# A change to a kernel

A Trainium2 kernel in Tile. Each change is traced through the code before it is run; then its result is given, and at the end why.

## The inputs

From the reference program:

~~~python
D_MODEL = 1024
BATCH = 1
SEQ = 256
DEPTH = 2
N_MEM = 256
D_MIX = D_MODEL
CONV_HEADS = 4
CONV_DIM = D_MIX // 4
CONV_WIDTH = 3
REC_HEADS = 4
REC_DIM = D_MIX // 2
REC_HEAD_DIM = REC_DIM // REC_HEADS
REC_EXPAND = 128
REC_FDIM = REC_HEADS * REC_EXPAND
CHUNK = 64
POOL_DIM = D_MIX - CONV_DIM - REC_DIM
POOL_WINDOWS = (2, 4, 8, 16)
POOL_GROUP = POOL_DIM // len(POOL_WINDOWS)
D_IN = 3 * CONV_DIM + 2 * REC_FDIM + 2 * REC_DIM + POOL_DIM
CA_HEADS = 4
CA_HEAD_DIM = D_MODEL // CA_HEADS
D_FF = 2816
ALPHA = (2.0 * DEPTH) ** 0.25
BETA = (8.0 * DEPTH) ** -0.25
LN_EPS = 1e-5
RMS_EPS = 1e-6
HEAD_DIM = 64
ROPE_THETA = 10000.0
EPS = 1e-6
Q_BLOCK = 128
A_HEADS = 4
MOBA_BLOCK = 256
MOBA_TOPK = 3
B_HEADS = 8
B_KV_HEADS = 2
WINDOW = 128
C_HEADS = 4
C_HALF = HEAD_DIM // 2
N_BRANCH = 3
CONV_W = 3
A_W = A_HEADS * HEAD_DIM
B_QW = B_HEADS * HEAD_DIM
B_KVW = B_KV_HEADS * HEAD_DIM
C_W = C_HEADS * HEAD_DIM
IN_COLS = sum(IN_SIZES)
_drawn_inputs = setup_inputs
def setup_inputs(seed=0):
    out = dict(first_inputs(seed))
    for name, value in second_inputs(seed + 1).items():
        if name != "x":
            out[name + "_2"] = value
    return out
def setup_inputs(seed=0):
    import zlib
    import numpy as np
    out = dict(_drawn_inputs(seed))
    spreads = {}
    factors = {'rec_norm_g': 8.0,
     'pool_scale': 8.0,
     'attn_norm_2': 2.759,
     'qn_a_2': 8.0,
     'kn_a_2': 8.0,
     'qn_b_2': 8.0,
     'kn_b_2': 8.0,
     'sinks_2': 5.985,
     'qn_c_2': 6.21,
     'kn_c_2': 5.924,
     'lam_k1_2': 6.246,
     'subln_2': 4.83,
     'mlp_norm_2': 3.692,
     'conv_b_2': 6.39}
    for name, (base, spread) in spreads.items():
        noise = np.random.default_rng([zlib.crc32(name.encode()), seed]).standard_normal(out[name].shape)
        drawn = base * np.exp(spread * noise) if base else spread * noise
        out[name] = __import__('jax').numpy.asarray(drawn.astype(out[name].dtype))
    for name, factor in factors.items():
        out[name] = (out[name] * factor).astype(out[name].dtype)
    return out
~~~

## The kernel

This version passes the check below. Parts that the changes do not touch are left out, as marked.

~~~python
from contextlib import ExitStack
import numpy as np
import concourse.bass as bass
import concourse.tile as tile
from concourse import mybir
from concourse.masks import make_identity
F32 = mybir.dt.float32
F32R = mybir.dt.float32r
U8 = mybir.dt.uint8
AF = mybir.ActivationFunctionType
OP = mybir.AluOpType
AX = mybir.AxisListType
PSUM = bass.MemoryType.PSUM
D = 1024
DEPTH = 2
DFF = 2816
NC_FF = DFF // 256
# ... lines 18 to 22 left out
MIX_ORDER = (0, 1, 6, 7, 2, 3, 4, 5)
def _slabs(w, kts=None):
    k, n = w.shape
    kts = list(range(k // 128)) if kts is None else list(kts)
# ... lines 27 to 41 left out
    return np.concatenate(out, axis=0)
# ... lines 43 to 51 left out
def _pack(i):
# ... lines 53 to 124 left out
    def rope(dim):
        inv = 1.0 / (f(10000.0) ** (np.arange(0, dim, 2, dtype=f) / f(dim)))
        ang = np.arange(256, dtype=f)[:, None] * inv.astype(f)[None, :]
        c, s = np.cos(ang).astype(f), np.sin(ang).astype(f)
        return np.concatenate([c, c], axis=1), np.concatenate([-s, s], axis=1)
    c64, s64 = rope(64)
# ... lines 131 to 155 stand in the diff
        self.big = ctx.enter_context(tc.tile_pool(name="big", bufs=self.SLOTS))
        self.mid = ctx.enter_context(tc.tile_pool(name="mid", bufs=8))
        self.acc = ctx.enter_context(tc.tile_pool(name="acc", bufs=4, space=PSUM))
# ... lines 159 to 165 stand in the diff
        self.uses = {}
        self.nload = 0
        self.nprep = 0
# ... lines 169 to 174 stand in the diff
        return self.mid.tile([128, 256], dtype, tag="m", name=name)
# ... lines 176 to 254 stand in the diff
            cell = {}
            def out(c=c, cell=cell):
                if "p" not in cell:
                    cell["p"] = self.bank(self.acc, "lin")
                return cell["p"]
            half = len(kts) // 2
            for s in range(2):
                units = []
                for j in range(half):
                    k = s * half + j
                    b = blocks[c * (len(kts) // 2) + k // 2]
# ... lines 266 to 272 stand in the diff
        for j in range(n):
# ... lines 274 to 296 left out
    def setup(self):
        nc, ins, sm = self.nc, self.ins, self.small
        self.h = [None, None]
        self.xt = [None, None]
        for hf in range(2):
# ... lines 302 to 307 left out
        def const(key, shape, dtype=F32):
            t = sm.tile(shape, dtype, name=key)
# ... lines 310 to 319 stand in the diff
        self.nc.gpsimd.dma_start(lv[:, :768], ins["levels"])
# ... lines 321 to 355 left out
    def layer_norm(self, hf, banks, scale, gb, to_x=True, tail=None):
# ... lines 357 to 369 left out
        self.rsqrt(ve, 1)
# ... lines 371 to 383 stand in the diff
        if tail is not None:
            yield from tail(hf)
    def hidden(self, hf, ps, hts):
        nc = self.nc
# ... lines 388 to 394 stand in the diff
        hts.append(ht)
    def ffn_phase(self, hidden, finish):
        nf = NC_FF
# ... lines 398 to 402 left out
        blocks = {}
# ... lines 404 to 406 left out
        for hf in range(2):
# ... lines 408 to 415 left out
            for kind, c in order:
                bl = blocks[kind, c]
                if kind == "G":
# ... lines 419 to 423 left out
                    for s in range(2):
                        units = []
                        for j in range(4):
                            k = 4 * s + j
# ... lines 428 to 441 stand in the diff
                        for n in range(2):
                            units.append((bl[j], 512 * n, 512,
# ... lines 444 to 464 stand in the diff
        zfq, vg, zc, self.mix, self.rec = [None] * 2, [None] * 2, [None] * 2, [None] * 2, [None] * 2
        self.va, self.ka, self.pua, self.uta = None, None, None, None
        chains = {}
        def done(hf):
            def f(c, ps):
# ... lines 470 to 484 left out
                else:
                    nc.vector.tensor_tensor(zc[hf][:, 512:768], zc[hf][:, 256:512], ps[:, 0:256], OP.mult)
                    nc.scalar.activation(zc[hf][:, 768:1024], ps[:, 256:512], AF.Copy)
                    chains["c", hf] = self.spawn(self.conv_pool(hf, l, zc))
            return f
# ... lines 490 to 496 stand in the diff
        def done_out(hf):
            def f(c, ps):
                banks[hf].append(ps)
# ... lines 500 to 510 stand in the diff
    def new_mix(self, hf):
        if self.mix[hf] is None:
            self.mix[hf] = self.new_xt("mix")
        return self.mix[hf]
    def scores(self, hf, l, zfq):
# ... lines 516 to 522 stand in the diff
            nc.scalar.activation(ft[:, :512], tp, AF.Copy)
# ... lines 524 to 537 left out
                nc.tensor.matmul(out[:, 128 * j:128 * j + 128], k[:, j, :], q[:, j, :], start=True, stop=True)
# ... lines 539 to 553 stand in the diff
            nb = 64 // m
# ... lines 555 to 564 left out
            if m < 64:
# ... lines 566 to 571 stand in the diff
                for b in range(nb):
                    s0, t0 = 2 * m * b, 2 * m * b + m
# ... lines 574 to 592 stand in the diff
        for j in range(4):
            s = slice(128 * j, 128 * j + 128)
            nc.tensor.matmul(ps[:, s], S[:, j, :], vg[hf][:, s], start=True, stop=(hf == 0))
            if hf == 1:
                nc.tensor.matmul(ps[:, s], r["X"][:, j, :], vg[0][:, s], start=False, stop=True)
        on = self.b4("on")
# ... lines 599 to 604 left out
        for j in range(4):
# ... lines 606 to 612 stand in the diff
            kt = 2 + j
            self.split_scaled(mix[kt // 4], kt % 4, tp[:, 128 * j:128 * j + 128], self.cols1[l][:, 8 + j:9 + j])
    def conv_pool(self, hf, l, zcs):
# ... lines 616 to 622 stand in the diff
        ut = self.tiny([128, 2, 130], "ut")
# ... lines 624 to 627 left out
        self.uta = ut
# ... lines 629 to 635 left out
# ... lines 636 to 642 stand in the diff
# ... lines 643 to 646 left out
            else:
# ... lines 648 to 650 left out
# ... lines 651 to 657 stand in the diff
            for e in range(2):
                g = 2 * j + e
# ... lines 660 to 666 stand in the diff
        tok = []
        for mh in range(2):
            mm = self.b4("mem")
# ... lines 670 to 684 stand in the diff
            nc.scalar.activation(self.kT[c][:, :, 128 * mh:128 * mh + 128],
                                 tp.rearrange("p (a s) -> p a s", a=4), AF.Copy)
        def done_k(mh):
# ... lines 688 to 694 stand in the diff
                if c == 0:
                    self.v[mh] = self.b4("v")
                nc.scalar.activation(self.v[mh][:, 512 * c:512 * c + 512], ps, AF.Copy)
# ... lines 698 to 716 stand in the diff
# ... lines 717 to 723 left out
            for e in range(2):
                s = slice(256 * e, 256 * e + 256)
                nc.scalar.activation(p[:, s], ps[:, s], AF.Exp, bias=mx[:, 2 + e:3 + e], scale=1.0 / 16,
                                     accum_out=mx[:, 4 + e:5 + e])
            nc.vector.reciprocal(mx[:, 4:6], mx[:, 4:6])
# ... lines 729 to 739 stand in the diff
# ... lines 740 to 748 left out
        def done_q(hf):
            def f(c, ps):
                qt = self.b4("qt")
                nc.scalar.activation(qt[:, :512], ps, AF.Copy)
                ch[hf, c] = self.spawn(attend(hf, c, qt))
            return f
# ... lines 755 to 760 stand in the diff
        def done_o(hf):
            def f(c, ps):
                banks[hf].append(ps)
# ... lines 764 to 774 stand in the diff
        self.rope = []
        for hf in range(2):
# ... lines 777 to 779 left out
        self.cols2 = []
        for l in range(DEPTH):
            t = self.small.tile([128, 17], F32, name=f"cols2{l}")
            nc.gpsimd.dma_start(t, ins["cols2"][l])
            self.cols2.append(t)
    def consts2_layer(self, l):
        nc, ins = self.nc, self.ins
        self.conv2 = self.tiny([128, NC_FF * 16], "conv2", bufs=1)
        nc.gpsimd.dma_start(self.conv2, ins["conv2"][l])
        rows = self.tiny([128, 776], "rows2", bufs=1)
        src = ins["rows2"]
# ... lines 791 to 793 left out
        for hf in range(2):
# ... lines 795 to 817 left out
    def rms(self, hf, cols):
        nc = self.nc
        x = self.h[hf]
        xn = self.b4("xn")
        ss = self.tiny([128, 1], "xss")
        nc.scalar.activation(xn, x, AF.Square, accum_out=ss)
# ... lines 824 to 834 stand in the diff
                self.split_scaled(self.xt[hf][j], i, tp[:, 128 * i:128 * i + 128], cols[:, k:k + 1])
    def residual(self, hf, banks, cols):
# ... lines 837 to 860 left out
        for (h0, h1, tb) in tabs:
# ... lines 862 to 869 left out
    def mixer2(self, l):
# ... lines 871 to 875 left out
        ch = {}
        def tab(kind, hf, qk):
            return self.tab[kind, hf][:, :, qk, :]
        def qk_chain(hf, ps, nh, w, tabs, key, kb=False):
# ... lines 880 to 886 stand in the diff
                self.qk2[hf][tl] = self.b4("qkT")
            dst = self.qk2[hf][tl][:, o0:o0 + n]
            nc.scalar.activation(dst, tp[:, :n], AF.Copy)
# ... lines 890 to 918 left out
        for hf in range(2):
# ... lines 920 to 927 left out
            units = [(b2[k // 4], 256 * (k % 4), 256, lambda k=k, xf=xf: xf(k), out, k == 0, k == 7)
                     for k in range(8)]
            segs.append(Seg(units, None, lambda cell=cell, d=d: d(4, cell.pop("p"))))
# ... lines 931 to 946 stand in the diff
            yf = self.xget(lambda hf=hf: self.yt[hf])
            for n in range(2):
# ... lines 949 to 953 left out
                def part(brs, n=n, hf=hf, cell=cell):
                    g = self.gate[hf]
                    s = slice(512 * n, 512 * n + 512)
                    if self.mg[hf] is None:
                        self.mg[hf] = self.b4("mg")
                    mg = self.mg[hf]
                    for br in brs:
                        ps = cell.pop(br)
                        if br == 1:
                            nc.vector.tensor_tensor(mg[:, s], ps, g[1][:, s], OP.mult)
                        else:
                            nc.vector.tensor_tensor(g[br][:, s], ps, g[br][:, s], OP.mult)
# ... lines 966 to 982 stand in the diff
            def f(c, ps):
                banks[hf].append(ps)
                if c == 1:
# ... lines 986 to 998 stand in the diff
        nk = 128 * (hf + 1)
        ps = self.bank(self.wps, "as")
# ... lines 1001 to 1013 left out
    def pv(self, hf, p3, n, w, vcol):
        nc = self.nc
        nk = hf + 1
        tiles = [(i, kh) for i in range(n) for kh in range(nk)]
        pT = self.b4("pT")
        for g in range(0, len(tiles), 4):
# ... lines 1020 to 1033 stand in the diff
            self.split(yt[kt0 // 4], kt0 % 4, tp[:, 0:128 * n], n)
# ... lines 1035 to 1063 left out
    def attn_a(self, hf, ch):
        yield from self.wait(ch, [("qa", 0), ("qa", hf)])
# ... lines 1066 to 1068 left out
        on = self.k1("aon")
# ... lines 1070 to 1076 stand in the diff
    def attn_b(self, hf, ch):
        yield from self.wait(ch, [("kb", 0), ("kb", hf), ("qb", hf), ("a", hf)])
# ... lines 1079 to 1081 left out
        on = self.b4("bon")[:, :512]
        n = 4 if hf == 0 else 2
        for t0 in range(0, 4, n):
# ... lines 1085 to 1091 stand in the diff
    def attn_c(self, hf, ch):
        nc = self.nc
        yield from self.wait(ch, [("qc", 0), ("qc", hf), ("b", hf)])
# ... lines 1095 to 1097 left out
        on = self.k1("con")
        for h in range(4):
            p3 = self.group_scores(hf, [(32 * h, 32, 128 * t, 256 + 128 * t) for t in range(2)], q, ks, False)
            pv, sm = self.softmax_group(p3, 2, nk, 32 ** -0.5)
# ... lines 1102 to 1108 stand in the diff
        sq = self.k1("csq").rearrange("p (h d) -> p h d", h=4)
        ss = self.tiny([128, 4], "css")
# ... lines 1111 to 1116 left out
    def mlp(self, l, last):
        nc = self.nc
        edge = {}
        cv = self.conv2.rearrange("p (c j k) -> p c j k", c=NC_FF, j=4)
# ... lines 1121 to 1127 stand in the diff
            w = cv[:, c]
            for j in range(4):
                nc.scalar.activation(y[:, j, :], t4[:, j, :], AF.Identity, bias=w[:, j, 3:4], scale=w[:, j, 2:3])
            for j in range(4):
                for k, s in ((1, 1), (0, 2)):
                    nc.vector.scalar_tensor_tensor(y[:, j, s:], t4[:, j, :128 - s], w[:, j, k:k + 1], y[:, j, s:],
                                                   OP.mult, OP.add)
            if hf == 0:
                e = self.tiny([128, 4, 2], "edge", bufs=6)
                nc.vector.tensor_copy(e, t4[:, :, 126:128])
                edge[c] = e
            else:
                e = edge.pop(c)
                x = self.tiny([128, 4, 3], "edgx", bufs=2)
                nc.vector.tensor_tensor(x[:, :, 0:2], e, w[:, :, 0:1].to_broadcast([128, 4, 2]), OP.mult)
# ... lines 1143 to 1187 stand in the diff
def kernel(**inputs):
    import concourse.bacc as _bacc
    from concourse.bass_utils import run_bass_kernel_spmd as _run
    arrays = _pack({k: np.asarray(v) for k, v in inputs.items()})
    nc = _bacc.Bacc("TRN2", target_bir_lowering=False, num_devices=1)
    ins = {k: nc.dram_tensor(f"in_{k}_dram", a.shape, mybir.dt.from_np(a.dtype), kind="ExternalInput").ap()
           for k, a in arrays.items()}
# ... lines 1195 to 1199 left out
~~~

## The check

Each version is built for the chip and then run in the instruction-level simulator with its race detector on. The run must end, and the outputs must be finite and agree with the reference within bounds. A version can fail by a data race, a semaphore race, a deadlock, NaN or inf, wrong values, a read of memory that it has not written, or a refusal by the build. The simulator fills memory that was never written with NaN and refuses most reads of bytes that still belong to an earlier tile. Tile gives a tile its slot at its first write; tiles of one tag take their slots in the order in which the code first writes them, while other ready work may be reordered; a deadlock over slots is found when the kernel is built. The race detector takes semaphore waits and drains, with what follows from them, as order. Queue order serves between TensorE's matmuls and transposes, except in the row-tile case below; on another engine it does not order a compute instruction's write after an earlier compute instruction's read, whatever the distance. It also counts as data races, when nothing orders them, two engines on one PSUM bank and 32-partition quadrant, reads included; two matmuls from different row tiles of one tiling mode into one bank and quadrant; and two Pool instructions in which different Q7 cores both read or both write the same 16 partitions, the cores being counted from each operand's start partition. A wait on an engine's compute instruction covers its earlier compute instructions. Most reads of SBUF or PSUM bytes last written under another tensor's name are refused, padding included.

## Change 1, to the kernel above

~~~diff
--- before.py
+++ after.py
@@ -131,25 +131,57 @@
     c32, s32 = rope(32)
     a["rope"] = np.concatenate([c64, s64, c32, s32], axis=1).reshape(2, 128, 192)
     return {k: np.ascontiguousarray(v) for k, v in a.items()}
+class At(float):
+    pass
 class Chain:
-    def __init__(self, gen, ready):
-        self.gen, self.ready, self.done = gen, ready, False
-    def step(self, now):
+    def __init__(self, kern, gen):
+        self.k, self.gen, self.ready, self.done = kern, gen, kern.t, False
+    def step(self):
+        k = self.k
+        outer, k.mark = k.mark, k.t
         try:
             d = next(self.gen)
-            self.ready = max(now, self.ready) + (d or 0.0)
         except StopIteration:
-            self.done = True
+            d, self.done = None, True
+        if d is None or self.done:
+            self.ready = max(k.mark, k.t)
+        elif isinstance(d, At):
+            self.ready = max(d, k.t)
+        elif isinstance(d, float):
+            self.ready = k.t + d
+        else:
+            self.ready = max(k.t, k.when[d.tensor.name])
+        k.mark = outer
 class Seg:
-    def __init__(self, units, pre=None, post=None):
-        self.units, self.pre, self.post = units, pre, post
+    def __init__(self, units, deps=None, post=None):
+        self.units, self.deps, self.post = units, deps, post
+class Engine:
+    def __init__(self, kern, key, eng):
+        self.k, self.key, self.eng = kern, key, eng
+    def __getattr__(self, name):
+        fn = getattr(self.eng, name)
+        def call(*args, **kw):
+            r = fn(*args, **kw)
+            self.k.issued(self.key, name, [a for a in list(args) + list(kw.values()) if hasattr(a, "tensor")],
+                          kw.get("accum_out") is not None)
+            return r
+        return call
+class Engines:
+    def __init__(self, kern, nc):
+        self.tensor = Engine(kern, "pe", nc.tensor)
+        self.scalar = Engine(kern, "act", nc.scalar)
+        self.vector = Engine(kern, "dve", nc.vector)
+        self.gpsimd = Engine(kern, "pool", nc.gpsimd)
+        self.sync = Engine(kern, "sp", nc.sync)
 class Kernel:
     LAG = 3
-    UNIT = 0.65
     RAW = 4
     SLOTS = 40
+    LATENCY = {"pe": 0.25, "act": 0.25, "dve": 0.2, "pool": 0.25}
     def __init__(self, ctx, tc, ins, out, nblocks, debug=None):
-        self.tc, self.nc, self.ins, self.out = tc, tc.nc, ins, out
+        self.tc, self.ins, self.out = tc, ins, out
+        self.raw_nc = tc.nc
+        self.nc = Engines(self, tc.nc)
         self.debug = debug
         self.nblocks = nblocks
         self.small = ctx.enter_context(tc.tile_pool(name="small", bufs=1))
@@ -159,7 +191,12 @@
         self.wps = ctx.enter_context(tc.tile_pool(name="wps", bufs=2, space=PSUM))
         self.tps = ctx.enter_context(tc.tile_pool(name="tps", bufs=2, space=PSUM))
         ctx.enter_context(tc.manual_schedule())
-        self.t = 0.0
+        self.mark = 0.0
+        self.free = dict.fromkeys(("pe", "act", "dve", "pool", "sp", "dma"), 0.0)
+        self.when = {}
+        self.read = {}
+        self.psum = {}
+        self.banks = {}
         self.chains = []
         self.raw = {}
         self.blk = {}
@@ -169,6 +206,10 @@
         self.live = 0
         self.ring = 12
         self.nblk = 0
+        self.used = 0
+        self.half = ([], [])
+        self.pos = [0, 0]
+        self.todo = None
     def b4(self, name, dtype=F32):
         return self.big.tile([128, 1024], dtype, tag="b", name=name)
     def k1(self, name, dtype=F32):
@@ -176,79 +217,183 @@
     def tiny(self, shape, name, bufs=2, dtype=F32):
         return self.small.tile(shape, dtype, tag=name, name=name, bufs=bufs)
     def bank(self, pool, name):
-        return pool.tile([128, 512], F32, tag="p", name=name)
+        t = pool.tile([128, 512], F32, tag="p", name=name)
+        used = self.banks.setdefault(id(pool), [])
+        n = 4 if pool is self.acc else 2
+        self.psum[t.tensor.name] = self.when[t.tensor.name] = \
+            self.psum[used[-n]] if len(used) >= n else 0.0
+        used.append(t.tensor.name)
+        return t
+    @property
+    def t(self):
+        return self.free["pe"]
+    @t.setter
+    def t(self, v):
+        self.free["pe"] = v
+    def issued(self, key, name, aps, accum):
+        names = [a.tensor.name for a in aps]
+        start = self.free[key]
+        if name == "dma_start":
+            start = max(self.free["dma"], self.t, self.when.get(names[1], 0.0))
+            size = 4e-6 * float(np.prod(aps[0].shape))
+            self.free["dma"] = start + size / 0.33
+            end = start + 2.0 + size / 0.33
+            self.when[names[0]] = end
+            return
+        for n in names:
+            start = max(start, self.when.get(n, 0.0))
+        start = max(start, self.read.get(names[0], 0.0))
+        size = max(int(np.prod(a.shape[1:])) for a in aps)
+        ptr = sum(1 for a in aps[1:] if int(np.prod(a.shape[1:])) == 1) if size > 1 else 0
+        if key == "pe":
+            n = int(np.prod(aps[2].shape[1:])) if name == "matmul" else 256
+            if name == "matmul" and aps[1].dtype == F32:
+                n *= 4
+            dur = 0.0026 + n / 2400.0
+        elif key == "act":
+            dur = (size + 80) / 1200.0 + 0.093 * (ptr + accum)
+        elif key == "dve":
+            fast = name in ("tensor_scalar", "tensor_copy") and names[1] not in self.psum
+            cyc = size * (0.5 if fast else 8.0 if name == "reciprocal" else 1.0)
+            dur = (cyc + 68 + 62 * ptr) / 960.0
+        else:
+            dur = 0.7
+        end = start + dur
+        self.free[key] = end
+        for n in names[1:]:
+            self.read[n] = max(end, self.read.get(n, 0.0))
+        end += self.LATENCY[key]
+        self.when[names[0]] = max(end, self.when.get(names[0], 0.0))
+        for n in names:
+            if n in self.psum:
+                self.psum[n] = max(self.psum[n], end)
+        self.mark = max(self.mark, end)
     def load_more(self):
         while self.nload < min(self.nblocks, self.nprep + self.RAW):
             n = self.nload
             self.raw[n] = self.b4("raw")
             self.nc.sync.dma_start(self.raw[n], self.ins["w_stream"][n])
             self.nload += 1
+    def prep_one(self):
+        nc = self.nc
+        n = self.nprep
+        self.load_more()
+        hi, lo = self.b4("wh", F32R), self.b4("wl", F32R)
+        raw = self.raw.pop(n)
+        for e in ("act", "dve"):
+            self.free[e] = max(self.free[e], self.t - 1.0)
+        mark = self.mark
+        nc.scalar.activation(hi, raw, AF.Copy)
+        nc.vector.tensor_tensor(lo, raw, hi.bitcast(F32), OP.subtract)
+        self.mark = mark
+        self.blk[n] = (hi, lo)
+        self.nprep += 1
+        self.live += 1
+        self.load_more()
     def prep_more(self):
-        nc = self.nc
         while self.nprep < self.nblocks and self.live < self.ring:
-            n = self.nprep
-            self.load_more()
-            hi, lo = self.b4("wh", F32R), self.b4("wl", F32R)
-            raw = self.raw.pop(n)
-            nc.scalar.activation(hi, raw, AF.Copy)
-            nc.vector.tensor_tensor(lo, raw, hi.bitcast(F32), OP.subtract)
-            self.blk[n] = (hi, lo)
-            self.nprep += 1
-            self.live += 1
-            self.load_more()
+            spare = self.nprep - self.used
+            if spare >= 3 and self.free["dve"] > self.t + 0.3:
+                break
+            self.prep_one()
     def take(self, k):
         b = list(range(self.nblk, self.nblk + k))
         self.nblk += k
         return b
-    def spawn(self, gen, delay=0.0):
-        c = Chain(gen, self.t + delay)
+    def spawn(self, gen):
+        c = Chain(self, gen)
         self.chains.append(c)
         return c
     def pump(self):
-        for c in list(self.chains):
-            while not c.done and c.ready <= self.t:
-                c.step(self.t)
-            if c.done and c in self.chains:
-                self.chains.remove(c)
-    def need(self, c):
-        while c is not None and not c.done:
-            self.t = max(self.t, c.ready)
-            self.pump()
-    def run(self, seg):
-        nc = self.nc
-        if seg.pre:
-            seg.pre()
+        again = True
+        while again:
+            again = False
+            for c in list(self.chains):
+                while not c.done and c.ready <= self.t:
+                    c.step()
+                    again = True
+                if c.done and c in self.chains:
+                    self.chains.remove(c)
+        self.prep_more()
+    def idle(self, until=None):
+        nxt = [c.ready for c in self.chains]
+        if until is not None:
+            nxt.append(until)
+        assert nxt, "nothing left to wait for"
+        self.t = max(self.t + 0.01, min(nxt))
+        self.pump()
+    def finish(self, c):
+        while not c.done:
+            self.idle()
+    def run(self, hf, seg):
+        nc = self.nc
         last = {}
         for i, u in enumerate(seg.units):
             last[u[0]] = i
         for i, (b, off, n, xf, out, start, stop) in enumerate(seg.units):
-            self.prep_more()
-            assert b in self.blk, (b, self.nprep, self.live)
+            while b not in self.blk:
+                assert self.live < self.ring, (b, self.nprep, self.live)
+                self.prep_one()
+            self.used = max(self.used, b + 1)
             hi, lo = self.blk[b]
             xh, xl = xf()
             o = out()
             nc.tensor.matmul(o, xh, hi[:, off:off + n], start=start, stop=False)
             nc.tensor.matmul(o, xl, hi[:, off:off + n], start=False, stop=False)
             nc.tensor.matmul(o, xh, lo[:, off:off + n], start=False, stop=stop)
-            self.t += self.UNIT * n / 512.0
             if last[b] == i:
                 self.uses[b] = self.uses.get(b, 0) + 1
                 if self.uses[b] == 2:
                     del self.blk[b]
                     self.live -= 1
-                    self.prep_more()
             if seg.post and i == len(seg.units) - 1:
                 seg.post()
             self.pump()
     def phase(self, a, b):
-        n = len(a)
-        assert len(b) == n
-        for i in range(n + self.LAG):
-            if i < n:
-                self.run(a[i])
-            if 0 <= i - self.LAG < n:
-                self.run(b[i - self.LAG])
-    def linear(self, xf, nchunk, blocks, done, pre=None, kts=range(8), start_bank=None):
+        assert len(a) == len(b)
+        self.half[0].extend(a)
+        self.half[1].extend(b)
+    def peek(self, hf):
+        while self.pos[hf] >= len(self.half[hf]):
+            if self.todo is None or hf == 1:
+                return None
+            if next(self.todo, None) is None:
+                self.todo = None
+        return self.half[hf][self.pos[hf]]
+    def startable(self, hf, seg):
+        end = 0.0
+        for c in (seg.deps() if seg.deps else ()):
+            if c is None or not c.done:
+                return None
+            end = max(end, c.ready)
+        need = max(u[0] for u in seg.units) + 1 - self.nprep
+        if need > 0 and self.live + need > self.ring:
+            return None
+        return end
+    def main(self, program):
+        self.todo = program
+        while True:
+            self.pump()
+            a, b = self.peek(0), self.peek(1)
+            if a is None and b is None:
+                break
+            lag = self.pos[0] - self.pos[1]
+            ta = self.startable(0, a) if a is not None else None
+            tb = self.startable(1, b) if b is not None and lag > 0 else None
+            now = self.t + 0.05
+            ra, rb = ta is not None and ta <= now, tb is not None and tb <= now
+            if ra and (lag < self.LAG + 1 or not rb):
+                hf = 0
+            elif rb:
+                hf = 1
+            else:
+                known = [x for x in (ta, tb) if x is not None]
+                self.idle(min(known) if known else None)
+                continue
+            seg = (a, b)[hf]
+            self.pos[hf] += 1
+            self.run(hf, seg)
+    def linear(self, xf, nchunk, blocks, done, deps=None, kts=range(8)):
         segs = []
         kts = list(kts)
         for c in range(nchunk):
@@ -266,7 +411,7 @@
                     units.append((b, 512 * (k % 2), 512, lambda k=k: xf(kts[k]), out,
                                   k == 0, k == len(kts) - 1))
                 post = (lambda c=c, cell=cell: done(c, cell.pop("p"))) if s else None
-                segs.append(Seg(units, pre if (c == 0 and s == 0) else None, post))
+                segs.append(Seg(units, deps if (c == 0 and s == 0) else None, post))
         return segs
     def transposes(self, src, n, k=None):
         tp = self.bank(self.tps, "tp")
@@ -310,10 +455,12 @@
             nc.gpsimd.dma_start(t, ins[key])
             return t
         self.const = const
-        for hf in range(2):
+        def x_in(hf):
+            yield self.h[hf]
             self.xt[hf] = self.new_xt("x")
             for q in range(2):
                 self.to_xt(self.h[hf], self.xt[hf], q)
+        self.next = {hf: self.spawn(x_in(hf)) for hf in range(2)}
     def consts1(self):
         ins = self.ins
         lv = self.b4("lv")
@@ -371,13 +518,16 @@
         if to_x:
             self.xt[hf] = self.new_xt("x")
         self.h[hf] = r
+        m = []
         for j in range(2):
             s = slice(512 * j, 512 * j + 512)
             nc.vector.tensor_scalar(r[:, s], r[:, s], mv[:, 0:1], ve, OP.subtract, OP.mult)
             nc.vector.tensor_tensor(r[:, s], r[:, s], g[:, s], OP.mult)
             nc.vector.tensor_tensor(r[:, s], r[:, s], b[:, s], OP.add)
-            yield 5.0 if j == 0 else 2.0
-            if to_x:
+            m.append(At(self.mark))
+        if to_x:
+            for j in range(2):
+                yield m[j]
                 self.to_xt(r, self.xt[hf], j)
         if self.debug is not None:
             self.debug(self, hf, r)
@@ -388,7 +538,7 @@
         sg, hid = self.k1("sg"), self.k1("hid")
         nc.scalar.activation(sg, ps[:, 0:256], AF.Silu)
         nc.vector.tensor_tensor(hid, sg, ps[:, 256:512], OP.mult)
-        yield 1.5
+        yield None
         tp = self.transposes(lambda j: hid[:, 128 * j:128 * j + 128], 2)
         ht = self.tiny([128, 2, 2, 128], "ht", bufs=6, dtype=F32R)
         self.split(ht, 0, tp[:, 0:256], 2)
@@ -428,14 +578,14 @@
                             units.append((bl[k // 2], 512 * (k % 2), 512,
                                           lambda k=k, hf=hf: self.xget(lambda: self.xt[hf])(k),
                                           out, k == 0, k == 7))
-                        pre = post = None
+                        deps = post = None
                         if c == 0 and s == 0:
-                            pre = lambda hf=hf: self.ready(hf)
+                            deps = lambda hf=hf: self.ready(hf)
                         if s:
                             def post(hf=hf, c=c, cell=cell, hc=hc, hts=hts):
                                 hts[c] = []
                                 hc[c] = self.spawn(hidden(hf, cell.pop("p"), hts[c], c))
-                        segs.append(Seg(units, pre, post))
+                        segs.append(Seg(units, deps, post))
                 else:
                     units = []
                     for j in range(2):
@@ -444,21 +594,22 @@
                                           lambda j=j, c=c, hts=hts: (hts[c][0][:, 0, j, :], hts[c][0][:, 1, j, :]),
                                           lambda n=n, acc=acc: acc(n),
                                           c == 0 and j == 0, c == nf - 1 and j == 1))
-                    pre = lambda c=c, hc=hc: self.need(hc[c])
+                    deps = lambda c=c, hc=hc: [hc.get(c)]
                     post = None
                     if c == nf - 1:
                         def post(hf=hf, accs=accs):
                             finish(hf, [accs.pop(0), accs.pop(1)])
-                    segs.append(Seg(units, pre, post))
+                    segs.append(Seg(units, deps, post))
             both.append(segs)
         self.phase(*both)
+        yield True
     def ready(self, hf):
-        self.need(self.next.get(hf))
+        return [self.next[hf]]
     def ffn(self, idx, tail=None, to_x=True):
         gb = self.load_gb(idx)
         def finish(hf, banks):
             self.next[hf] = self.spawn(self.layer_norm(hf, banks, 2.0, gb, to_x, tail))
-        self.ffn_phase(lambda hf, ps, hts, c: self.hidden(hf, ps, hts), finish)
+        yield from self.ffn_phase(lambda hf, ps, hts, c: self.hidden(hf, ps, hts), finish)
     def mixer(self, l):
         nc = self.nc
         self.load_pool(l)
@@ -490,7 +641,8 @@
         bl = self.take(24)
         self.phase(*[self.linear(self.xget(lambda hf=hf: self.xt[hf]), 6, bl, done(hf),
                                  lambda hf=hf: self.ready(hf)) for hf in range(2)])
-        self.mem_kv(l)
+        yield True
+        yield from self.mem_kv(l)
         gb = self.load_gb(4 * l + 1)
         bl = self.take(8)
         banks = [[], []]
@@ -500,11 +652,11 @@
                 if c == 1:
                     self.next[hf] = self.spawn(self.layer_norm(hf, banks[hf], 1.0, gb))
             return f
-        def pre(hf):
-            for k in ("s", "c", "r"):
-                self.need(chains[k, hf])
+        def deps(hf):
+            return [chains.get((k, hf)) for k in ("c", "r")]
         self.phase(*[self.linear(self.xget(lambda hf=hf: self.mix[hf]), 2, bl, done_out(hf),
-                                 lambda hf=hf: pre(hf), kts=MIX_ORDER) for hf in range(2)])
+                                 lambda hf=hf: deps(hf), kts=MIX_ORDER) for hf in range(2)])
+        yield True
     def load_pool(self, l):
         self.wpool = self.tiny([64, 4, 128], "wpool", bufs=1)
         self.nc.gpsimd.dma_start(self.wpool, self.ins["pool_w"][l])
@@ -516,7 +668,7 @@
         nc = self.nc
         def v4(t, o):
             return t[:, o:o + 512].rearrange("p (h t) -> p h t", h=4)
-        yield 1.0
+        yield zfq
         tp = self.transposes(lambda j: zfq[:, 128 * j:128 * j + 128], 4)
         qk, ft, sa = self.b4("qk"), self.b4("ft"), self.b4("sa")
         if l == 0:
@@ -539,15 +691,16 @@
         def keep(ps, lev):
             mk = self.levels[:, 128 * lev:128 * lev + 128][:, None, :].to_broadcast([128, 4, 128])
             nc.vector.copy_predicated(S, mk, ps.rearrange("p (h t) -> p h t", h=4))
-        yield 2.0
+        yield None
         ps = self.bank(self.wps, "lev")
         product(ps)
         nc.vector.tensor_tensor(qk[:, :512], qk[:, :512], ft[:, :512], OP.mult)
+        at = At(self.mark)
         keep(ps, 0)
         T, off = ft[:, :512], 512
         m = 1
         while m <= 64:
-            yield 1.2
+            yield at
             ps = self.bank(self.wps, "lev")
             p4 = ps.rearrange("p (h t) -> p h t", h=4)
             product(ps)
@@ -566,6 +719,7 @@
                 T2 = ft[:, off:off + nbk]
                 nc.vector.tensor_tensor(T2, tv[:, :, 0], tv[:, :, 1], OP.mult)
                 T, off = T2, off + nbk
+            at = At(self.mark)
             if m <= 16:
                 keep(ps, 1 + LEVELS.index(m))
             else:
@@ -574,19 +728,18 @@
                     nc.scalar.activation(S[s0:s0 + m, :, t0:t0 + m], p4[s0:s0 + m, :, t0:t0 + m], AF.Copy)
             m *= 2
         self.rec[hf] = {"S": S, "q": q, "k": k}
-        yield 1.0
         if hf == 1:
+            yield at
             ps = self.bank(self.wps, "lev")
             ka = self.rec[0]["k"]
             for j in range(4):
                 nc.tensor.matmul(ps[:, 128 * j:128 * j + 128], ka[:, j, :], q[:, j, :], start=True, stop=True)
             nc.scalar.activation(sa[:, 512:], ps, AF.Copy)
             self.rec[hf]["X"] = v4(sa, 512)
-            yield 1.0
     def recur(self, hf, l, chains, vg):
         nc = self.nc
-        while not chains["s", hf].done:
-            yield 0.3
+        yield from self.wait(chains, [("s", hf)])
+        yield vg[hf]
         r = self.rec[hf]
         S = r["S"]
         ps = self.bank(self.wps, "o")
@@ -606,7 +759,7 @@
             s = slice(128 * j, 128 * j + 128)
             nc.vector.scalar_tensor_tensor(on[:, s], ps[:, s], ss[:, j:j + 1], vg[hf][:, 512 + 128 * j:640 + 128 * j],
                                            OP.mult, OP.mult)
-        yield 4.5
+        yield None
         tp = self.transposes(lambda j: on[:, 128 * j:128 * j + 128], 4)
         mix = self.new_mix(hf)
         for j in range(4):
@@ -616,7 +769,9 @@
         nc = self.nc
         zc = zcs[hf]
         cw = self.cols1[l]
-        yield 1.0
+        yield zc
+        while hf == 1 and self.uta is None:
+            yield 0.3
         mix = self.new_mix(hf)
         src = [zc[:, 512:640], zc[:, 640:768], zc[:, 0:128], zc[:, 128:256]]
         tp = self.transposes(lambda j: src[j], 4)
@@ -636,7 +791,6 @@
         nc.vector.tensor_tensor(y, y, tp[:, 256:512].rearrange("p (a t) -> p a t", a=2), OP.mult)
         nc.scalar.activation(mix[0][:, 0, 0:2, :], y, AF.Copy)
         nc.vector.tensor_tensor(mix[0][:, 1, 0:2, :], y, mix[0][:, 0, 0:2, :].bitcast(F32), OP.subtract)
-        yield 0.0
         ps = self.bank(self.wps, "pool")
         for g in range(4):
             u = zc[:, 768 + 64 * g:832 + 64 * g]
@@ -651,7 +805,7 @@
                 nc.tensor.matmul(o[:, 16:128], u, bd[:, 16:128], start=True, stop=True)
         pl = self.tiny([64, 512], "pl", bufs=1)
         nc.scalar.activation(pl, ps[0:64, :], AF.Copy)
-        yield 1.2
+        yield None
         ps = self.bank(self.wps, "pool2")
         for j in range(2):
             o = ps[:, 128 * j:128 * j + 128]
@@ -660,7 +814,6 @@
                 nc.tensor.matmul(o, self.wpool[:, g, :], pl[:, 128 * g:128 * g + 128], start=(e == 0), stop=(e == 1))
         for j in range(2):
             self.split_scaled(mix[1], 2 + j, ps[:, 128 * j:128 * j + 128], cw[:, 6 + j:7 + j])
-        yield 1.0
     def mem_kv(self, l):
         nc = self.nc
         mt = [None, None]
@@ -670,15 +823,16 @@
             nc.gpsimd.dma_start(mm, self.ins["mem"][mh])
             tok.append(mm)
         self.kT = [None, None]
+        kch = self.kch = {}
         self.v = [None, None]
         def mem_in(mh):
             mt[mh] = self.new_xt("memt")
+            yield tok[mh]
             for q in range(2):
                 self.to_xt(tok[mh], mt[mh], q)
-                yield 0.5
         mc = [self.spawn(mem_in(mh)) for mh in range(2)]
         def k_chain(mh, c, kt):
-            yield 1.0
+            yield kt
             tp = self.transposes(lambda j: kt[:, 128 * j:128 * j + 128], 4)
             if self.kT[c] is None:
                 self.kT[c] = self.b4("kT").rearrange("p (a s) -> p a s", a=4)
@@ -688,7 +842,7 @@
             def f(c, ps):
                 kt = self.b4("ktok")
                 nc.scalar.activation(kt[:, :512], ps, AF.Copy)
-                self.spawn(k_chain(mh, c, kt))
+                kch[mh, c] = self.spawn(k_chain(mh, c, kt))
             return f
         def done_v(mh):
             def f(c, ps):
@@ -698,19 +852,24 @@
             return f
         bl = self.take(8)
         self.phase(*[self.linear(self.xget(lambda mh=mh: mt[mh]), 2, bl, done_k(mh),
-                                 lambda mh=mh: self.need(mc[mh])) for mh in range(2)])
+                                 lambda mh=mh: [mc[mh]]) for mh in range(2)])
+        yield True
         bl = self.take(8)
         self.phase(*[self.linear(self.xget(lambda mh=mh: mt[mh]), 2, bl, done_v(mh)) for mh in range(2)])
+        yield True
     def cross(self, l):
         nc = self.nc
         self.ot = [None, None]
         ch = {}
+        kch = self.kch
         def attend(hf, c, qt):
-            yield 1.0
+            yield qt
             tp = self.transposes(lambda j: qt[:, 128 * j:128 * j + 128], 4)
             qT = qt[:, 512:]
             nc.scalar.activation(qT, tp, AF.Copy)
-            yield 1.2
+            yield None
+            while not all(k in kch and kch[k].done and kch[k].ready <= self.t for k in ((0, c), (1, c))):
+                yield 0.3
             ps = self.bank(self.wps, "sc")
             for e in range(2):
                 for d in range(2):
@@ -729,11 +888,11 @@
             for e in range(2):
                 s = slice(256 * e, 256 * e + 256)
                 nc.vector.tensor_scalar(p[:, s], p[:, s], mx[:, 4 + e:5 + e], None, OP.mult)
-            yield 4.5
+            yield None
             tp = self.transposes(lambda j: p[:, 128 * j:128 * j + 128], 4)
             pT = p[:, 512:]
             nc.scalar.activation(pT, tp, AF.Copy)
-            yield 1.2
+            yield None
             ps = self.bank(self.wps, "po")
             for e in range(2):
                 for d in range(2):
@@ -755,6 +914,7 @@
         bl = self.take(8)
         self.phase(*[self.linear(self.xget(lambda hf=hf: self.xt[hf]), 2, bl, done_q(hf),
                                  lambda hf=hf: self.ready(hf)) for hf in range(2)])
+        yield True
         gb = self.load_gb(4 * l + 2)
         bl = self.take(8)
         banks = [[], []]
@@ -764,11 +924,9 @@
                 if c == 1:
                     self.next[hf] = self.spawn(self.layer_norm(hf, banks[hf], 1.0, gb))
             return f
-        def pre(hf):
-            for c in range(2):
-                self.need(ch[hf, c])
         self.phase(*[self.linear(self.xget(lambda hf=hf: self.ot[hf]), 2, bl, done_o(hf),
-                                 lambda hf=hf: pre(hf)) for hf in range(2)])
+                                 lambda hf=hf: [ch.get((hf, c)) for c in range(2)]) for hf in range(2)])
+        yield True
     def consts2(self):
         nc, ins = self.nc, self.ins
         self.amask = self.const("amask", [128, 256])
@@ -824,11 +982,13 @@
         nc.vector.tensor_scalar(ss, ss, 1.0 / D, 1e-6, OP.mult, OP.add)
         self.rsqrt(ss, 1)
         self.xt[hf] = self.new_xt("x")
+        m = []
         for j in range(2):
             s = slice(512 * j, 512 * j + 512)
             nc.vector.tensor_scalar(xn[:, s], x[:, s], ss, None, OP.mult)
+            m.append(At(self.mark))
         for j in range(2):
-            yield 3.5 if j == 0 else 0.5
+            yield m[j]
             tp = self.transposes(lambda i: xn[:, 512 * j + 128 * i:512 * j + 128 * i + 128], 4)
             for i in range(4):
                 k = 4 * j + i
@@ -880,7 +1040,7 @@
             o = self.b4("qkr")
             n = nh * w
             self.head_norm_rope(hf, ps, nh, w, tabs, o[:, :n])
-            yield 6.0
+            yield None
             tp = self.transposes(lambda j: o[:, 128 * j:128 * j + 128], n // 128)
             tl, o0 = {"a": (0, 0), "qb": (0, 512), "c": (1, 0), "kb": (1, 512)}[key]
             if tl not in self.qk2[hf]:
@@ -931,16 +1091,16 @@
             segs += self.linear(xf, 6, b3, lambda c, ps, d=d: d(c + 5, ps))
             both.append(segs)
         self.phase(*both)
+        yield True
         wb = self.take(8)
         self.mg = [None, None]
         mch = {}
         self.mt2 = [None, None]
         def merge_chain(hf):
-            yield 3.0
+            yield self.mg[hf]
             self.mt2[hf] = self.new_xt("mt2")
             for q in range(2):
                 self.to_xt(self.mg[hf], self.mt2[hf], q)
-                yield 0.5
         both = []
         for hf in range(2):
             segs = []
@@ -966,17 +1126,17 @@
                             nc.vector.tensor_tensor(mg[:, s], mg[:, s], g[br][:, s], OP.add)
                     if 2 in brs and n == 1:
                         mch[hf] = self.spawn(merge_chain(hf))
-                def pre(br, hf=hf):
-                    for b in br:
-                        self.need(ch[b, hf])
+                def deps(br, hf=hf):
+                    return [ch.get((b, hf)) for b in br]
                 def mk(k, br, k0, k1, n=n, yf=yf, out=out):
                     return (wb[4 * n + k // 2], 512 * (k % 2), 512, lambda k=k: yf(k),
                             lambda br=br: out(br), k == k0, k == k1)
-                segs.append(Seg([mk(k, 1, 0, 3) for k in range(4)], lambda pre=pre: pre("b"), lambda part=part: part((1,))))
+                segs.append(Seg([mk(k, 1, 0, 3) for k in range(4)], lambda deps=deps: deps("b"), lambda part=part: part((1,))))
                 segs.append(Seg([mk(k, 0, 4, 5) for k in (4, 5)] + [mk(k, 2, 6, 7) for k in (6, 7)],
-                                lambda pre=pre: pre("ac"), lambda part=part: part((0, 2))))
+                                lambda deps=deps: deps("ac"), lambda part=part: part((0, 2))))
             both.append(segs)
         self.phase(*both)
+        yield True
         bl = self.take(8)
         banks = [[], []]
         def done_out(hf):
@@ -986,13 +1146,14 @@
                     self.next[hf] = self.spawn(self.residual(hf, banks[hf], self.cols2[l][:, 8:16]))
             return f
         self.phase(*[self.linear(self.xget(lambda hf=hf: self.mt2[hf]), 2, bl, done_out(hf),
-                                 lambda hf=hf: self.need(mch[hf])) for hf in range(2)])
+                                 lambda hf=hf: [mch.get(hf)]) for hf in range(2)])
+        yield True
     def new_yt(self, hf):
         if self.yt[hf] is None:
             self.yt[hf] = self.new_xt("yt")
         return self.yt[hf]
     def wait(self, ch, keys):
-        while not all(k in ch and ch[k].done for k in keys):
+        while not all(k in ch and ch[k].done and ch[k].ready <= self.t for k in keys):
             yield 0.3
     def group_scores(self, hf, heads, q, k, window):
         nc = self.nc
@@ -1020,14 +1181,14 @@
             grp = tiles[g:g + 4]
             tp = self.transposes(lambda j: p3[:, grp[j][0], 128 * grp[j][1]:128 * grp[j][1] + 128], len(grp))
             nc.scalar.activation(pT[:, 128 * g:128 * (g + len(grp))], tp[:, :128 * len(grp)], AF.Copy)
-        yield 1.2
+        yield None
         ps = self.bank(self.wps, "pvo")
         for x, (i, kh) in enumerate(tiles):
             nc.tensor.matmul(ps[:, w * i:w * i + w], pT[:, 128 * x:128 * x + 128],
                              self.v2[kh][:, vcol(i):vcol(i) + w], start=(kh == 0), stop=(kh == nk - 1))
         self.po = ps
     def y_out(self, hf, on, kt0, n, g=None):
-        yield 1.5
+        yield None
         tp = self.transposes(lambda j: on[:, 128 * j:128 * j + 128], n)
         yt = self.new_yt(hf)
         if g is None:
@@ -1070,7 +1231,7 @@
         for b in range(2):
             p3 = self.group_scores(hf, [(64 * b, 64, 128 * t, 256 + 128 * t) for t in range(2)], q, ks, False)
             pv, sm = self.softmax_group(p3, 2, nk, 0.125)
-            yield 4.5
+            yield None
             yield from self.pv(hf, pv, 2, 64, lambda i: 64 * (2 * i + b))
             self.head_out(on, self.po, [b, 2 + b], sm)
         yield from self.y_out(hf, on, 4, 2)
@@ -1085,7 +1246,7 @@
             for b in range(2):
                 p3 = self.group_scores(hf, [(64 * b, 64, 128 * t, 0) for t in range(t0, t0 + n)], q, ks, True)
                 pv, sm = self.softmax_group(p3, n, nk, 0.125, self.sinks[:, 4 * b + t0:4 * b + t0 + n])
-                yield 5.0
+                yield None
                 yield from self.pv(hf, pv, n, 64, lambda i: 256 + 64 * b)
                 self.head_out(on, self.po, [2 * t + b for t in range(t0, t0 + n)], sm)
         yield from self.y_out(hf, on, 0, 4)
@@ -1102,7 +1263,7 @@
             nc.vector.tensor_scalar(sm[:, 1:2], sm[:, 1:2], self.neglam, None, OP.mult)
             nc.vector.tensor_scalar(pv[:, 0, :], pv[:, 0, :], sm[:, 0:1], None, OP.mult)
             nc.vector.scalar_tensor_tensor(pv[:, 0, :], pv[:, 1, :], sm[:, 1:2], pv[:, 0, :], OP.mult, OP.add)
-            yield 5.0
+            yield None
             yield from self.pv(hf, pv, 1, 64, lambda i: 384 + 64 * h)
             nc.scalar.activation(on[:, 64 * h:64 * h + 64], self.po[:, :64], AF.Copy)
         v = on.rearrange("p (h d) -> p h d", h=4)
@@ -1121,7 +1282,9 @@
         def hidden(hf, ps, hts, c):
             u = self.b4("u")
             nc.scalar.activation(u[:, :512], ps, AF.Copy)
-            yield 1.0
+            yield u
+            while hf == 1 and c not in edge:
+                yield 0.3
             tp = self.transposes(lambda j: u[:, 128 * j:128 * j + 128], 4)
             t4 = tp.rearrange("p (j t) -> p j t", j=4)
             y = u[:, 512:].rearrange("p (j t) -> p j t", j=4)
@@ -1143,45 +1306,47 @@
                 nc.vector.tensor_tensor(x[:, :, 2], e[:, :, 1], w[:, :, 1], OP.mult)
                 nc.vector.tensor_tensor(y[:, :, 0:2], y[:, :, 0:2], x[:, :, 0:2], OP.add)
                 nc.vector.tensor_tensor(y[:, :, 0], y[:, :, 0], x[:, :, 2], OP.add)
+            yield None
             s = self.k1("ms").rearrange("p (j t) -> p j t", j=2)
             nc.scalar.activation(s, y[:, 0:2, :], AF.Silu)
             nc.vector.tensor_tensor(s, s, y[:, 2:4, :], OP.mult)
+            yield None
             ht = self.tiny([128, 2, 2, 128], "ht", bufs=6, dtype=F32R)
             nc.scalar.activation(ht[:, 0], s, AF.Copy)
             nc.vector.tensor_tensor(ht[:, 1], s, ht[:, 0].bitcast(F32), OP.subtract)
             hts.append(ht)
-            yield 4.0
         def finish(hf, banks):
             self.next[hf] = self.spawn(self.residual(hf, banks, None if last else self.cols2[l + 1][:, 0:8]))
-        self.ffn_phase(hidden, finish)
+        yield from self.ffn_phase(hidden, finish)
     def build(self):
-        self.next = {}
         self.load_more()
         self.setup()
         self.prep_more()
         self.consts1()
         self.lower_bound()
+        self.main(self.program())
+        for hf in range(2):
+            self.finish(self.next[hf])
+    def program(self):
         for l in range(DEPTH):
             self.ring = 12
-            self.ffn(4 * l)
+            yield from self.ffn(4 * l)
             self.ring = 8
-            self.mixer(l)
-            self.cross(l)
+            yield from self.mixer(l)
+            yield from self.cross(l)
             self.ring = 12
             if l < DEPTH - 1:
-                self.ffn(4 * l + 3)
+                yield from self.ffn(4 * l + 3)
         self.consts2()
         self.consts2_layer(0)
-        self.ffn(4 * DEPTH - 1, tail=lambda hf: self.rms(hf, self.cols2[0][:, 0:8]), to_x=False)
+        yield from self.ffn(4 * DEPTH - 1, tail=lambda hf: self.rms(hf, self.cols2[0][:, 0:8]), to_x=False)
         for l in range(DEPTH):
             self.ring = 8
-            self.mixer2(l)
+            yield from self.mixer2(l)
             self.ring = 12
-            self.mlp(l, l == DEPTH - 1)
+            yield from self.mlp(l, l == DEPTH - 1)
             if l + 1 < DEPTH:
                 self.consts2_layer(l + 1)
-        for hf in range(2):
-            self.need(self.next[hf])
 def _body(tc, ins, out, nblocks, debug=None):
     with ExitStack() as ctx:
         Kernel(ctx, tc, ins, out, nblocks, debug).build()
~~~

### Trace

1. The diff in order.
 - `Chain`, `Seg`, `At`: readiness now comes from modelled times, and `pre` becomes `deps`, a list of chains.
 - `Engine`/`Engines`: wrap the issuing calls and update `free`, `when`, `read`, `psum`.
 - `bank`: the same tiles, plus bookkeeping.
 - `prep_one`/`prep_more`: raw, hi and lo tiles of tag "b" (40 slots), now prepared according to modelled time.
 - `pump`, `idle`, `finish`: replace `need`.
 - `phase`: only appends to `self.half`. `peek`, `startable` and `main` choose the half to run.
 - `linear`, `hidden`, `ffn_phase`, `mixer`, `mem_kv`, `cross`, `mixer2`, `mlp`: deps lists, `yield None` or a tile, and `yield True` after each phase.
 - `conv_pool`, the mlp `hidden` and `attend`: wait loops for `uta`, `edge` and `kch`.
 - `build`/`program`: the layer loop becomes a generator that `peek(0)` pulls.

2. Do the wrappers alter instructions? `r = fn(*args, **kw)` passes everything through, and the model is plain Python. `yield zfq` looks up `k.when[d.tensor.name]`. The yielded tiles `self.h`, `tok`, `kt`, `qt` and `u` are first written through `self.nc` (`tok` by `nc.gpsimd.dma_start`, `qt` by `nc.scalar.activation`), where `issued` sets `when[names[0]]`. The writes of `zfq` and `vg` are left out. `At` is tested before `float`, so its absolute time is not added to `k.t`. `make_identity` is called in left-out lines, so what it is handed cannot be seen.

3. Do the waits dropped from the emission order lose data order? Tile makes the semaphores from the tile accesses, so emission order has to put each writer before its readers. In `recur` the removed loop is replaced by `yield from self.wait(chains, [("s", hf)])`, and the `c` and `r` deps then include `s`. For the carry, `while hf == 1 and c not in edge: yield 0.3` keeps `edge.pop(c)` after `edge[c] = e`. For `uta` the new loop does the same.

4. Order across the two halves. `peek(0)` runs at every turn of `main`. When `pos[0] >= len(half[0])` it calls `next(self.todo)`, whatever half 1 still has to run. Before the change, `phase` ran `for i in range(n + self.LAG)`, so both halves had ended before the code after it ran. Now the code after a phase is emitted as soon as half 0 ends. The question is which of that code writes a tile whose earlier holder half 1 still reads.

5. How far behind is half 1 then? `if ra and (lag < self.LAG + 1 or not rb): hf = 0` gives, with both halves ready: lag 0, 1, 2, 3 runs half 0, up to 4. At 4 half 1 runs, giving 3, then half 0 again, giving 4. So in steady state the last segment of half 0 leaves lag 4. If half 1 is not ready, the lag may be larger. If half 0 waits for its last chain, half 1 may close part of the gap.

6. Code pulled at such a moment: after `mlp(0)` its `yield True` has been taken, and the next pull goes on to `if l + 1 < DEPTH: self.consts2_layer(l + 1)`. That runs `self.conv2 = self.tiny([128, NC_FF * 16], "conv2", bufs=1)` and at once `nc.gpsimd.dma_start(self.conv2, ins["conv2"][l])`. The tag has one slot. Its holder is the layer-0 conv2, which `mlp(0)` keeps in `cv` and reads in `w = cv[:, c]` through `bias=w[:, j, 3:4]`, `scale=w[:, j, 2:3]` and the taps.

7. Does half 1 have such reads left? NC_FF is 11. A G chunk is two segments and a D chunk one. The order list is left out, but `ht` has bufs=6, which suits about three per half, so G leads D by about two at most. With a lead of one, the tail is G10a, G10b, D9, D10, and lag 4 leaves all of G10 of half 1. With a lead of two, the tail is G10a, G10b, D8, D9, D10, and lag 4 leaves G10b. The hidden chain of half 1, chunk 10, is spawned in the `post` of G10b, so its reads of `cv[:, 10]` are emitted after the new conv2 DMA.

8. Could half 0 stall on D10 and let half 1 catch up? The modelled hidden chain is one copy of 0.5 us, four transposes, four activations near 0.36, eight vector operations near 0.27, then the silu and the split: with the modelled latencies about 10 to 11 us. A segment costs at least 12 × 0.216 = 2.6 us. Between G10b and D10 of half 0, at alternation, lie about four segments, some 10 us or more, with a lead of two, so D10 is likely ready and the lag stays at 4. With a lead of one the chain may hold D10 back and half 1 may gain a segment or two. Its own chunk-10 chain would still need to run its reads before half 0's D10 is issued, which is close.

9. What follows? The second conv2 gets its slot at its first write. That write needs the first conv2 released after all its accessors, and some of those come later. Its DMA waits for the reads of half 1. Those reads follow in emission order, under `manual_schedule`, and the slot request stands before them. Tiles of one tag are first written in code order, so the request cannot be passed over. This is a slot cycle, found when the kernel is built. Before the change, D10 of half 1 needed its chain finished before `consts2_layer(1)`, which closed it.

10. Other places. `wpool` (bufs=1) is rewritten in `load_pool(1)`, a whole `cross` and two FFNs after its last reads, so it is free. The blocks: `self.ring = 12` after `cross` is now set while half 1 may still hold kT, v, qt and ot. 24 block slots plus 4 raw is 28 of 40, kT and v add 4, and h, xt, ot, qt and the gain tiles add around 12. That sits near the limit, but the full tile list is left out, so no total can be formed; an overrun would also end as a slot cycle. Into the mixer, `live + need > self.ring` holds half 0 back until half 1 drains blocks.

11. Weighing. The data order holds wherever it is printed. The single-slot conv2 refill, pulled ahead of the last hidden chains of half 1, is the strongest fault, and the pressure on tag "b" points the same way. What remains open is the left-out chunk order. The forecast is a deadlock over slots found at the build.

Verdict before the run: it deadlocks (chance of passing: 24 in 100).

### Result

The version deadlocked.

~~~text
DeadlockException: Deadlock detected!
Tile conv2_13825 (needed by I-13826, InstDMACopy from kernel.py::164) is waiting for a slot of tag 'conv2' (without tag= or offset=, a tile's tag is its name) of pool 'small' (bufs=1); all of that tag's slots are held by conv2_8372.
If the tiles on a line above must be live at the same time, raise bufs= for their tag or give some of them another tag.
  line 1361, in kernel: with tile.TileContext(nc) as tc:
~~~

## Trying a fix

Step 6 found it, and step 9 drew the slot cycle: conv2_13825, written by I-13826, is the layer-1 refill pulled by `consts2_layer(1)`; conv2_8372 is the layer-0 holder of the only slot (bufs=1). The repair must place that refill after half 1's last layer-0 reads.

~~~diff
--- before.py
+++ after.py
@@ -941,8 +941,9 @@
             nc.gpsimd.dma_start(t, ins["cols2"][l])
             self.cols2.append(t)
+    def load_conv2(self, l):
+        self.conv2 = self.tiny([128, NC_FF * 16], "conv2", bufs=1)
+        self.nc.gpsimd.dma_start(self.conv2, self.ins["conv2"][l])
     def consts2_layer(self, l):
         nc, ins = self.nc, self.ins
-        self.conv2 = self.tiny([128, NC_FF * 16], "conv2", bufs=1)
-        nc.gpsimd.dma_start(self.conv2, ins["conv2"][l])
         rows = self.tiny([128, 776], "rows2", bufs=1)
         src = ins["rows2"]
@@ -1339,4 +1340,5 @@
                 yield from self.ffn(4 * l + 3)
         self.consts2()
+        self.load_conv2(0)
         self.consts2_layer(0)
         yield from self.ffn(4 * DEPTH - 1, tail=lambda hf: self.rms(hf, self.cols2[0][:, 0:8]), to_x=False)
@@ -1344,4 +1346,6 @@
             self.ring = 8
             yield from self.mixer2(l)
+            if l:
+                self.load_conv2(l)
             self.ring = 12
             yield from self.mlp(l, l == DEPTH - 1)
~~~

With the ring at 8, half 0 can end `mixer2(1)` only after half 1 has freed most of its blocks, so half 1 has passed D10 of `mlp(0)` and the conv2 reads are emitted. Space is unchanged, and the emission before the failing refill stays as it was. The risk is a second fault in layer 1, such as pressure on tag "b" or a left-out tile that `consts2_layer(1)` rewrites, which the first deadlock hid. A pass is more likely than not. Chance of passing: 71 in 100.

The patched version passed the check.

The run confirms that the moved refill ends the slot cycle in the check; the patched version was not run on a chip. It cures the fault and gives up only the early refill: layer 1's conv2 load now follows `mixer2(1)`. "The repair must place that refill" is too strong, since the cycle also needed the slot to be reused. `rows2` (bufs=1) is still refilled at the early pull; the lines that bind it to its readers are left out.

## Why change 1 failed

The rule comes from the message and the check: a slot of a tag is freed only after every access to its holder, and a wait for a slot that closes on itself is found at the build. Before the change, `phase` ran both halves to their end, and `self.need(hc[c])` finished each chain before its D segment, so no read of the old tile was left when the refill was emitted.

On a chip. The build stops while the instructions are being ordered, so no program exists and nothing reaches a chip.

The trace in hindsight. Steps 4 to 7 and 9 decided it: the early pull, the one-slot tag, the late reads of half 1. One reason in step 9 does not carry: the order of first writes within a tag does not show that "the request cannot be passed over" by half 1's reads, which are not first writes of that tag. The deadlock shows that the build did not order them ahead; how `manual_schedule` orders work is not printed. One count is off. Step 8 has "about four segments, some 10 us"; with step 7's guessed lead of two, alternation gives half 1, D8, half 1, D9, half 1, that is five, at least 13 us. This favours its conclusion that the lag stays at 4. The lead of G over D in step 7 was a guess, since the order list is left out; the run settles the doubt that half 1 might catch up, but not which chunk was late. Step 10's second worry, pressure on tag "b", rested on left-out tiles. The patched version keeps `SLOTS = 40` and the same `ring` settings, and passes, so step 11's "points the same way" has no support.

To carry over. When a change lets one half run into the next phase's code while the other half still has segments, check every tile refilled there whose tag has no slot to spare, whatever its `bufs=`, for accesses to the earlier holder that the slower half has yet to emit.
